# A change to a kernel

A Trainium2 kernel in Tile. Each change is traced through the code before it is run; then its result is given, and at the end why.

## The inputs

From the reference program:

~~~python
D_MODEL = 1024
BATCH = 1
SEQ = 512
DEPTH = 1
CHUNK = 64
N_META = 16
Q_BLOCK = 128
EPS = 1e-6
GLA_HEADS = 4
GLA_DK = 64
GLA_DV = 128
GLA_GATE_RANK = 16
GLA_TAU = 16.0
GLA_QK = GLA_HEADS * GLA_DK
GLA_VW = GLA_HEADS * GLA_DV
MLA_HEADS = 4
MLA_Q_RANK = 256
MLA_KV_RANK = 128
MLA_NOPE = 128
MLA_ROPE = 64
MLA_V = 128
MLA_OUT = MLA_HEADS * MLA_V
ROPE_BASE = 10000.0
D_MIX = GLA_VW + MLA_OUT
IN_WIDTHS = (GLA_QK, GLA_QK, GLA_VW, GLA_VW, GLA_GATE_RANK, MLA_Q_RANK, MLA_KV_RANK, MLA_ROPE)
D_IN = sum(IN_WIDTHS)
N_GROUPS = 8
EXPERTS_PER_GROUP = 8
N_EXPERTS = N_GROUPS * EXPERTS_PER_GROUP
TOP_K = 2
D_EXPERT = 512
MOE_BLOCK = 128
HG_HEADS = 8
HG_DK = 64
HG_DV = 64
HG_WIDTH = HG_HEADS * HG_DK
CONV_WIDTH = 512
CONV_K = 3
N_BRANCH = 2
PEER_HEADS = 8
PEER_NKEYS = 128
PEER_N = PEER_NKEYS * PEER_NKEYS
PEER_QDIM = 256
PEER_HALF = PEER_QDIM // 2
PEER_TOPK = 16
PEER_BLOCK = 128
IN_SPLITS = [HG_WIDTH] * 4 + [CONV_WIDTH] * 3 + [N_BRANCH * D_MODEL]
def setup_inputs(seed=0):
    out = dict(first_inputs(seed))
    for name, value in second_inputs(seed + 1).items():
        if name != "x":
            out[name + "_2"] = value
    return out
def setup_inputs(seed=0):
    import zlib
    import numpy as np
    out = dict(_drawn_inputs(seed))
    spreads = {}
    factors = {'mla_q_norm': 4.65,
     'mla_kv_norm': 3.791,
     'router_group_b': 11.61,
     'router_expert_b': 12.656,
     'hg_lb_logits_2': 4.142,
     'hg_out_norm_g_2': 12.171,
     'norm_final_g_2': 23.859,
     'gla_b_a': 3.236,
     'gla_out_norm': 6.238,
     'ffn_norm': 3.574,
     'norm_ffn_g_2': 10.805}
    for name, (base, spread) in spreads.items():
        noise = np.random.default_rng([zlib.crc32(name.encode()), seed]).standard_normal(out[name].shape)
        drawn = base * np.exp(spread * noise) if base else spread * noise
        out[name] = __import__('jax').numpy.asarray(drawn.astype(out[name].dtype))
    for name, factor in factors.items():
        out[name] = (out[name] * factor).astype(out[name].dtype)
    return out
~~~

## The kernel

This version passes the check below. Parts that the changes do not touch are left out, as marked.

~~~python
import math
from contextlib import ExitStack
import numpy as np
import concourse.bass as bass
import concourse.tile as tile
from concourse import mybir
from concourse._compat import with_exitstack
FT = mybir.dt.float32
FR = mybir.dt.float32r
BF = mybir.dt.bfloat16
F16 = mybir.dt.float16
I32 = mybir.dt.int32
U32 = mybir.dt.uint32
I8 = mybir.dt.int8
AF = mybir.ActivationFunctionType
OP = mybir.AluOpType
AX = mybir.AxisListType
PS = bass.MemoryType.PSUM
D = 1024
T = 512
NM = 16
L = T + NM
HL = L // 2
EPS = 1e-6
RING = 4
NEG = -1.0e30
_VECS = [("mix_norm", 8), ("gla_b_a", 2), ("gla_out_norm", 4), ("mla_q_norm", 2), ("mla_kv_norm", 1),
# ... lines 28 to 30 left out
VOFF = {}
# ... lines 32 to 35 left out
NV = _o
CONSTS = ["ident", "ones", "chunk_causal", "before", "blk4", "ones64"]
class K:
    pass
def _dbg(k, name, ap):
    if k.dbg is not None and name in k.dbg:
        k.nc.sync.dma_start(k.dbg[name], ap)
def split(k, pool, src, shape, tag, bufs, tags=None):
    nc = k.nc
    th, tl = tags or (tag + "h", tag + "l")
    hi = pool.tile(shape, FR, name=tag + "h", tag=th, bufs=bufs)
    lo = pool.tile(shape, FR, name=tag + "l", tag=tl, bufs=bufs)
    nc.scalar.activation(hi, src, AF.Copy)
    nc.vector.tensor_tensor(lo, src, hi.bitcast(FT), op=OP.subtract)
    return hi, lo
def mm3(k, outs, wh, wl, xh, xl, first=True, last=True):
    nc = k.nc
    kc = wh.shape[1]
    for c in range(kc):
        for n, (w, x) in enumerate(((wh, xh), (wh, xl), (wl, xh))):
            for o, s in outs:
                nc.tensor.matmul(o, w[:, c, :], x[:, c, s], start=first and c == 0 and n == 0,
                                 stop=last and c == kc - 1 and n == 2)
def phase_a(k):
    tc, nc, I = k.tc, k.nc, k.I
# ... lines 61 to 63 left out
    with ExitStack() as ctx:
        sb = ctx.enter_context(tc.tile_pool(name="a_sb", bufs=1, reuse_waits="tile"))
        wk = ctx.enter_context(tc.tile_pool(name="a_wk", bufs=2, reuse_waits="tile"))
        pools = ctx.enter_context(ExitStack())
        ps = pools.enter_context(tc.tile_pool(name="a_ps", bufs=2, reuse_waits="tile", space=PS))
        def pm(n=1, parts=128):
            if n == 1:
                t = ps.tile([128, 512], FT, name="mm", tag="mm", bufs=4)
            else:
                t = ps.tile([128, 2, 512], FT, name="uu", tag="uu", bufs=2)
            return t
        gain = lambda n, c: k.vecs[:, VOFF[n] + c:VOFF[n] + c + 1]
        xg = [sb.tile([128, 8, L], FR, name=f"xg{i}", tag="big", bufs=2) for i in range(2)]
        xh, xl = xg
        rstd = sb.tile([128, L], FT, name="rstd")
        pss = pm(2)
        rope = sb.tile([128, 2, L], FT, name="rope")
        nc.scalar.dma_start(rope, I["rope"])
        wa2 = sb.tile([80, 256], FT, name="wa2")
        nc.scalar.dma_start(wa2[64:80], I["w_a2"])
        rmask = sb.tile([128, L], FT, name="rmask")
# ... lines 85 to 87 left out
        mrow = sb.tile([1, 128], BF, name="mrow")
        nc.gpsimd.memset(mrow[:, 0:64], 1.0)
        nc.gpsimd.memset(mrow[:, 64:128], 0.0)
        nrow = sb.tile([1, 64], BF, name="nrow")
        nc.gpsimd.memset(nrow, NEG)
        for c in range(8):
# ... lines 94 to 97 left out
            sq = wk.tile([128, L], FT, name="sq", tag="t528", bufs=5)
# ... lines 99 to 104 left out
        rcol = sb.tile([128, 5], FT, name="rcol")
# ... lines 106 to 110 left out
        def wunit(w, c0, M, kc=8):
            return split(k, wk, w[:, :, c0:c0 + M], [128, kc, M], f"w{kc}", 2)
        def evac(dst, p, s=None):
            if s is None:
                nc.vector.tensor_tensor(dst.rearrange("p (a b) -> p a b", a=2), p[:dst.shape[0], :, :HL],
                                        r2[:dst.shape[0]], op=OP.mult)
            else:
                nc.vector.tensor_tensor(dst, p, rstd[:, s], op=OP.mult)
        def unit528(w, c0, M, dst):
            wh, wl = wunit(w, c0, M)
            p = pm(2)
            mm3(k, [(p[:M, i, :HL], s) for i, s in enumerate(halves)], wh, wl, xh, xl)
            evac(dst, p)
        def unit512(w, c0, dst):
            wh, wl = wunit(w, c0, 128)
            p = pm()
            mm3(k, [(p, X0)], wh, wl, xh, xl)
            evac(dst, p, X0)
        w = k.load(I["w_in0"], [128, 8, 208])
        X = sb.tile([80, L], FT, name="X")
        unit528(w, 128, 80, X)
        kv = sb.tile([128, L], FT, name="kv", tag="s2")
        unit528(w, 0, 128, kv)
        w = k.load(I["w_ink"], [128, 8, 256])
        kq = sb.tile([128, 4, L], FT, name="kq", tag="s10")
# ... lines 136 to 140 left out
        b = sb.tile([128, 2, L], FT, name="b", tag="s4")
        for c in range(2):
# ... lines 143 to 146 left out
            xa = wk.tile([128, L], FT, name="xa", tag="t528", bufs=5)
            e = wk.tile([128, L], FT, name="e", tag="t528", bufs=5)
            la = wk.tile([128, L], FT, name="la", tag="t528", bufs=5)
# ... lines 150 to 157 left out
        qz = sb.tile([128, 2, T], FT, name="qz")
# ... lines 159 to 164 left out
        dec = sb.tile([128, 2, 8], FT, name="dec")
        ke = sb.tile([128, 2, T], FT, name="ke")
        k2 = sb.tile([128, 2, L], FT, name="k2")
        for c in range(2):
            last = bx(c)[:, :, 63:64]
            nc.scalar.activation(dec[:, c], bx(c)[:, :, 63], AF.Exp, scale=1.0 / 16)
            eb = wk.tile([128, T], FT, name="eb", tag="t528", bufs=5)
            en = wk.tile([128, T], FT, name="en", tag="t528", bufs=5)
            el = wk.tile([128, L], FT, name="el", tag="t528", bufs=5)
# ... lines 174 to 184 left out
        vz = sb.tile([128, 5, 512], FT, name="vz")
# ... lines 186 to 197 left out
        def latent(z, n, cols, norm):
# ... lines 199 to 201 left out
            for c in range(kc):
                sq = wk.tile([128, L], FT, name="sq2", tag="t528", bufs=5)
# ... lines 204 to 206 left out
            rs = wk.tile([128, L], FT, name="rs", tag="t528", bufs=5)
# ... lines 208 to 213 left out
            hl = sb.tile([128, 2, kc, cols], FR, name=norm, tag="s5" if kc == 1 else "s8")
            hi, lo = hl[:, 0], hl[:, 1]
            for c in range(kc):
                y = wk.tile([128, L], FT, name="y", tag="t528", bufs=5)[:, :cols]
# ... lines 218 to 225 left out
        sr = sb.tile([128, 4, T], FT, name="sr")
# ... lines 227 to 233 left out
        qkn = sb.tile([128, 8, L], FT, name="qkn", tag="big", bufs=2)
# ... lines 235 to 240 left out
        vm = sb.tile([128, 5, 512], FT, name="vm", tag="s10")
# ... lines 242 to 249 left out
        qr = sb.tile([128, 2, T], FT, name="qr", tag="s4")
        for u in range(8):
# ... lines 252 to 260 left out
            else:
                t = wk.tile([128, T], FT, name="t", tag="t528", bufs=5)
                nc.vector.tensor_tensor(t, p, rope[:, 1, X0], op=OP.mult)
                nc.vector.tensor_tensor(qr[:, u - 6], qr[:, u - 6], t, op=OP.add)
        kr = sb.tile([128, L], FT, name="kr", tag="s2")
        t = wk.tile([128, L], FT, name="ts", tag="t528", bufs=5)
# ... lines 267 to 272 left out
        k2t = sb.tile([128, 5, 256], FT, name="k2t", tag="s5")
# ... lines 274 to 279 left out
        S = sb.tile([128, 2, 8, 128], FT, name="S", tag="s8")
# ... lines 281 to 294 left out
        Y = sb.tile([128, 8, T], FT, name="Y", tag="big", bufs=2)
        def gla(h):
# ... lines 297 to 302 left out
            att = wk.tile([128, 4, 128], FT, name="att", tag="t528", bufs=5)
# ... lines 304 to 313 left out
            sq = wk.tile([128, T], FT, name="sqo", tag="t528", bufs=5)
# ... lines 315 to 317 left out
            rs = wk.tile([128, T], FT, name="rso", tag="t528", bufs=5)
            nc.scalar.activation(rs, p2, AF.Sqrt, scale=1.0 / 128, bias=k.eps)
            nc.vector.reciprocal(rs, rs)
            y = wk.tile([128, T], FT, name="yo", tag="t528", bufs=5)
# ... lines 322 to 324 left out
        def mla_scores(h, j):
            a, c = h % 2, h // 2
            rows = slice(64 * a, 64 * a + 64)
            N = NM + 128 * (j + 1)
# ... lines 329 to 342 left out
            mx = wk.tile([128, 4], FT, name="mx", bufs=4)
            nc.vector.tensor_reduce(mx[:, 0:1], src, axis=AX.XY, op=OP.max, negate=True)
            nc.vector.tensor_scalar(mx[:, 1:2], mx[:, 0:1], scale, None, op0=OP.mult)
            P = wk.tile([128, L], FT, name="P", tag="P", bufs=3)
# ... lines 347 to 352 left out
        def mla_out(h, j, P, po):
# ... lines 354 to 358 left out
            PT = wk.tile([128, 5, 128], FT, name="PT", tag="PT", bufs=2)
# ... lines 360 to 366 left out
        for h in range(4):
            Ps = {0: mla_scores(h, 0)}
            gla(h)
            po = ps.tile([128, 512], FT, name="mm", tag="mm", bufs=4)
# ... lines 371 to 377 left out
        ps8 = ctx.enter_context(tc.tile_pool(name="a_ps8", bufs=1, reuse_waits="tile", space=PS))
        po = [ps8.tile([128, 512], FT, name=f"po{u}") for u in range(8)]
# ... lines 380 to 391 left out
def group_sums(k, p, c, sq, w=None):
    g = 32 * (c % 4)
    w = k.ones[:, 0:32] if w is None else w.to_broadcast([128, 32])
    k.nc.tensor.matmul(p[g:g + 32], w, sq, start=c < 4, stop=c >= 4, skip_group_check=True)
def group_cols(k, s, out):
    for j in range(T // 128):
        k.nc.tensor.matmul(out[:, j:j + 1], s[:, 128 * j:128 * j + 128], k.pick, start=True, stop=True)
def col_rsqrt(k, pool, v, tag):
    nc = k.nc
    tt, ts = nc.vector.tensor_tensor, nc.vector.tensor_scalar
    y, t = (pool.tile(list(v.shape), FT, name=f"{tag}{i}", bufs=1) for i in "yt")
    nc.scalar.activation(y, v, AF.Sqrt)
    nc.vector.reciprocal(y, y)
    tt(t, y, y, op=OP.mult)
    tt(t, t, v, op=OP.mult)
    ts(t, t, -0.5, 1.5, op0=OP.mult, op1=OP.add)
    tt(y, y, t, op=OP.mult)
    return y
def col_rows(k, p, y):
    for j in range(T // 128):
        k.nc.tensor.matmul(p[:, 128 * j:128 * j + 128], y[:, j:j + 1].to_broadcast([128, 128]), k.ident,
                           start=True, stop=True)
def token_rstd(k, wk, ps, x, n, out, tag="sq"):
    nc = k.nc
    p = ps()
    for c in range(len(x)):
        sq = wk.tile([128, T], FT, name="sq", tag=tag, bufs=3)
        nc.scalar.activation(sq, x[c], AF.Square)
        nc.tensor.matmul(p, k.ones, sq, start=c == 0, stop=c == len(x) - 1)
    nc.scalar.activation(out, p, AF.Sqrt, scale=1.0 / n, bias=k.eps)
    nc.vector.reciprocal(out, out)
def phase_b(k):
    tc, nc, I = k.tc, k.nc, k.I
    G, E = 16, 64
    gain = lambda n, c: k.vecs[:, VOFF[n] + c:VOFF[n] + c + 1]
    hx = k.hT[:, :, NM:]
    with ExitStack() as ctx:
        sb = ctx.enter_context(tc.tile_pool(name="b_sb", bufs=1, reuse_waits="tile"))
        wk = ctx.enter_context(tc.tile_pool(name="b_wk", bufs=2, reuse_waits="tile"))
        ps = ctx.enter_context(tc.tile_pool(name="b_ps", bufs=1, reuse_waits="tile", space=PS))
        k.ring2 = (ctx.enter_context(tc.tile_pool(name="b_ring", bufs=10, reuse_waits="tile")), 10)
        def pm(tag="m", bufs=2):
            return ps.tile([128, 512], FT, name="p" + tag, tag=tag, bufs=bufs)
        iof = sb.tile([128, 64], FT, name="iof")
        nc.gpsimd.iota(iof, pattern=[[1, 64]], base=0, channel_multiplier=0, allow_small_or_imprecise_dtypes=True)
        tid = sb.tile([128, 1], FT, name="tid")
        nc.gpsimd.iota(tid, pattern=[[1, 1]], base=1, channel_multiplier=1, allow_small_or_imprecise_dtypes=True)
        io1 = sb.tile([128, T], FT, name="io1")
        nc.gpsimd.iota(io1, pattern=[[1, T]], base=1, channel_multiplier=0, allow_small_or_imprecise_dtypes=True)
        onb = sb.tile([128, 128], BF, name="onb")
        nc.vector.tensor_copy(onb, k.ones)
        trb = sb.tile([128, 128], BF, name="trb")
        nc.vector.tensor_copy(trb, k.before)
        wr = sb.tile([128, 8, 72], FT, name="wr", tag="wr")
        nc.scalar.dma_start(wr, I["w_router"])
        rb = sb.tile([128, 72], FT, name="rb")
        nc.scalar.dma_start(rb, I["router_bias"])
        tt, ts, stt = nc.vector.tensor_tensor, nc.vector.tensor_scalar, nc.vector.scalar_tensor_tensor
        act = nc.scalar.activation
        gb = k.vecs[:, VOFF["ffn_norm"]:VOFF["ffn_norm"] + 8, None].to_broadcast([128, 8, 72])
        tt(wr, wr, gb, op=OP.mult)
        sums = pm("g", 1)
        lgp = [pm(tag) for tag in "xxoo"]
        for n, tag in enumerate(("xs", "xs", "yh", "yl")):
            sq = wk.tile([128, 2, T], FT, name="sq", tag=tag, bufs=1 + (tag == "xs"))
# ... lines 457 to 459 left out
        flat = lambda name, dt=FT: wk.tile([128, T], dt, name=name, tag="u", bufs=8)
# ... lines 461 to 464 left out
        v = sb.tile([128, 4], FT, name="v")
        ts(v, pt[:, 0:4], 1.0 / D, EPS, op0=OP.mult, op1=OP.add)
        rstd = col_rsqrt(k, sb, v, "rs")
        u3 = [sb.tile([128, 4, D], BF, name=f"u{n}") for n in range(3)]
        def rows(c4):
            for j in range(4):
                p = pm("m") if c4 or j < 2 else pm("r", 1)
                for c in range(4):
                    nc.tensor.transpose(p[:, 128 * c:128 * c + 128], hx[:, 4 * c4 + c, 128 * j:128 * j + 128], k.ident)
                a, b, c = (u[:, j, 512 * c4:512 * c4 + 512] for u in u3)
                r = flat("r")
                act(a, p, AF.Copy)
                tt(r, p, a, op=OP.subtract)
                act(b, r, AF.Copy)
                nc.gpsimd.tensor_tensor(c, r, b, op=OP.subtract)
# ... lines 480 to 483 left out
        lt = sb.tile([128, 4, 72], FT, name="lt", tag="wr")
# ... lines 485 to 488 left out
        sm = sb.tile([128, 24, 4], FT, name="sm")
        col = lambda i: sm[:, i]
        bc = lambda ap, n: ap[:, :, None].to_broadcast([128, 4, n])
        t8 = sb.tile([128, 4, 8], FT, name="t8")
# ... lines 493 to 495 left out
        tt(t8, gl, bc(col(0), 8), op=OP.is_equal)
        stt(t8, t8, -64.0, io8, op0=OP.mult, op1=OP.add)
        nc.vector.tensor_reduce(col(1), t8, axis=AX.X, op=OP.min)
        ts(col(1), col(1), 64.0, None, op0=OP.add)
        t9 = sb.tile([128, 4, 8], FT, name="t9")
        tt(t9, io8, bc(col(1), 8), op=OP.not_equal)
        ml = sb.tile([128, 4, 64], FT, name="ml")
        m8 = sb.tile([128, 4, 8], FT, name="m8")
        i8 = sb.tile([128, 4, 8], U32, name="i8")
# ... lines 505 to 509 left out
        e12 = sb.tile([128, 4, 2], FT, name="e12")
        nc.vector.tensor_copy(e12, i8[:, :, 0:2])
        o1 = sb.tile([128, 4, 64], FT, name="o1")
        o2 = sb.tile([128, 4, 64], FT, name="o2")
        tt(o1, io64, bc(e12[:, :, 0], 64), op=OP.is_equal)
        tt(o2, io64, bc(e12[:, :, 1], 64), op=OP.is_equal)
        mask = sb.tile([128, 4, 64], BF, name="mask")
        tt(mask, o1, o2, op=OP.add)
# ... lines 518 to 524 left out
        place = sb.tile([128, 4, 64], FT, name="place")
# ... lines 526 to 528 left out
        tt(t8, gl, bc(col(0), 8), op=OP.subtract)
# ... lines 530 to 534 left out
        ts(col(4), col(3), 1.0, None, op0=OP.add)
        nc.vector.reciprocal(col(4), col(4))
        tt(col(5), col(2), col(4), op=OP.mult)
        tt(col(6), col(5), col(3), op=OP.mult)
        tt(o1, o1, bc(col(5), 64), op=OP.mult)
        tt(o2, o2, bc(col(6), 64), op=OP.mult)
        tt(o1, o1, o2, op=OP.add)
        aux = sb.tile([128, 4, G, 17], BF, name="aux")
        rp = sb.tile([128, 3, 4], BF, name="rp")
        rest = sb.tile([128, 4], FT, name="rrest")
# ... lines 545 to 558 left out
        nr = sb.tile([128, 16], FT, name="nr")
        nri = sb.tile([1, 1], I32, name="nri")
# ... lines 561 to 565 left out
        def gather(g, place=place):
            sg = wk.tile([128, 4, 4, 32], BF, name="sg", bufs=2)
            for j in range(4):
                tt(sg[:, j], place[:, j, 4 * g:4 * g + 4, None].to_broadcast([128, 4, 32]), io32, op=OP.is_equal)
            xs = wk.tile([128, 8, 128], FT, name="xs", bufs=2)
            for c4 in range(2):
                p = pm("x", 2)
                for c in range(4):
                    o = slice(512 * c4 + 128 * c, 512 * c4 + 128 * c + 128)
                    for j in range(4):
                        for n, u in enumerate(u3):
                            nc.tensor.matmul(p[:, 128 * c:128 * c + 128], u[:, j, o], sg[:, j],
                                             start=j == 0 and n == 0, stop=j == 3 and n == 2)
                for c in range(4):
                    act(xs[:, 4 * c4 + c], p[:, 128 * c:128 * c + 128], AF.Copy, scale=gain("ffn_norm", 4 * c4 + c))
            pa = pm("m", 2)
            for j in range(4):
                nc.tensor.matmul(pa[:, 0:17], sg[:, j], aux[:, j, g], start=j == 0, stop=j == 3)
            ga = wk.tile([128, 4], FT, name="ga", bufs=2)
            t = wk.tile([128, 17], FT, name="gt", bufs=2)
            nc.vector.tensor_copy(t, pa[:, 0:17])
            t3 = t[:, 0:12].rearrange("p (a b) -> p a b", a=3)
            stt(t3, t3, 1.0, k.blk4[:, None, :].to_broadcast([128, 3, 4]), op0=OP.mult, op1=OP.mult,
                accum_out=ga[:, 0:1])
            tt(ga[:, 2:4], t[:, 12:15:2], t[:, 13:16:2], op=OP.add)
            tt(ga[:, 1:2], ga[:, 3:4], t[:, 16:17], op=OP.add)
            st = flat("st", FR)
            ts(st, io1, ga[:, 2:3], None, op0=OP.is_equal)
            return xs, ga, st
        def experts(g, nxt, after=None, which=None, early=()):
            xs, ga, st = nxt
            pg, pu = pm("g", 1), pm("r", 1)
            for p, n in ((pg, "expert_gate"), (pu, "expert_up")):
                for half in range(2):
                    ws, early = early or [k.load(I[n][4 * g + e, half], [128, 4, 512], which) for e in range(4)], ()
                    for c in range(4):
                        for e in range(4):
                            s = slice(32 * e, 32 * e + 32)
                            nc.tensor.matmul(p[s], xs[:, 4 * half + c, s], ws[e][:, c], start=half == 0 and c == 0,
                                             stop=half == 1 and c == 3, skip_group_check=True)
            hd = flat("hd")
            act(hd, pg, AF.Silu, scale=ga[:, 1:2])
            stt(hd, pu, ga[:, 1:2], hd, op0=OP.mult, op1=OP.mult)
            nxt = None if after is None else gather(after)
            p = pm("m", 2)
            for f in range(4):
                nc.tensor.transpose(p[:, 128 * f:128 * f + 128], hd[:, 128 * f:128 * f + 128], k.ident)
            ht = flat("ht").rearrange("p (a b) -> p a b", a=4)
            act(ht, p.rearrange("p (a b) -> p a b", a=4), AF.Copy)
            pd = [pm("x", 2) for _ in range(2)]
            for half in range(2):
                ws = [k.load(I["expert_down"][4 * g + e, half], [128, 2, 1024], which) for e in range(4)]
                for f in range(2):
                    for n in range(2):
                        for e in range(4):
                            s = slice(32 * e, 32 * e + 32)
                            nc.tensor.matmul(pd[n][s], ht[:, 2 * half + f, s], ws[e][:, f, 512 * n:512 * n + 512],
                                             start=half == 0 and f == 0, stop=half == 1 and f == 1,
                                             skip_group_check=True)
            yh = wk.tile([128, D], FR, name="yh", bufs=1)
            yl = wk.tile([128, D], FR, name="yl", bufs=1)
            for n in range(2):
                o = slice(512 * n, 512 * n + 512)
                nc.scalar.activation(yh[:, o], pd[n], AF.Copy, scale=ga[:, 0:1])
                stt(yl[:, o], pd[n], ga[:, 0:1], yh[:, o].bitcast(FT), op0=OP.mult, op1=OP.subtract)
            for c in range(8):
                p = pm("o", 2)
                nc.tensor.matmul(p, yh[:, 128 * c:128 * c + 128], st, start=True, stop=False)
                nc.tensor.matmul(p, yl[:, 128 * c:128 * c + 128], st, start=False, stop=True)
                tt(hx[:, c], hx[:, c], p, op=OP.add)
            return nxt
        nxt = gather(0)
        for g in range(G - 1):
            nxt = experts(g, nxt, g + 1 if g + 2 < G else None)
        early = [k.load(I["expert_gate"][4 * (G - 1) + e, 0], [128, 4, 512], 1) for e in range(4)]
        _, vals = nc.values_load_multi_w_load_instructions(
            nri[0:1, 0:1], min_val=0, max_val=15,
            skip_runtime_bounds_check_because="an expert holds no more than all 512 tokens")
        rest = sb.tile([128, 4, 64], FT, name="rest", tag="ml")
        nc.vector.tensor_copy(rest, place)
        with tc.For_i(0, vals[0], 1):
            ts(rest, rest, -32.0, None, op0=OP.add)
            for g in range(G):
                experts(g, gather(g, rest), which=2)
# ... lines 650 to 652 left out
LEVELS = (32, 16, 8, 4, 2, 1)
def phase_c(k):
    tc, nc, I = k.tc, k.nc, k.I
    gain = lambda n, c: k.vecs[:, VOFF[n] + c:VOFF[n] + c + 1]
    tt, ts, stt = nc.vector.tensor_tensor, nc.vector.tensor_scalar, nc.vector.scalar_tensor_tensor
    act = nc.scalar.activation
    hx = k.hT[:, :, NM:]
    with ExitStack() as ctx:
        sb = ctx.enter_context(tc.tile_pool(name="c_sb", bufs=1, reuse_waits="tile"))
        wk = ctx.enter_context(tc.tile_pool(name="c_wk", bufs=2, reuse_waits="tile"))
        ps = ctx.enter_context(tc.tile_pool(name="c_ps", bufs=1, reuse_waits="tile", space=PS))
        k.ring2 = (ctx.enter_context(tc.tile_pool(name="c_ring", bufs=2, reuse_waits="tile")), 2)
        hg = ctx.enter_context(ExitStack())
        hp = hg.enter_context(tc.tile_pool(name="c_hg", bufs=2, reuse_waits="tile"))
        def pm(tag="m", bufs=4):
            return ps.tile([128, 512], FT, name="p" + tag, tag=tag, bufs=4)
        def tmp(name, shape=(128, T), dt=FT):
            return wk.tile(list(shape), dt, name=name, tag="t", bufs=5)
        xh, xl = [sb.tile([128, 8, T], FR, name=f"xg{i}", tag="big", bufs=2) for i in range(2)]
        gg = sb.tile([128, 2, 8], FT, name="gg")
# ... lines 673 to 675 left out
        sums = [pm("h") for _ in range(2)]
# ... lines 677 to 688 left out
        rc = sb.tile([128, 3, 4], FT, name="rc")
        ts(rc[:, 0], pt[:, 0:4], 1.0 / D, EPS, op0=OP.mult, op1=OP.add)
        r1 = col_rsqrt(k, sb, rc[:, 0], "ra")
        tt(rc[:, 1], r1, r1, op=OP.mult)
        tt(rc[:, 1], rc[:, 1], pt[:, 4:8], op=OP.mult)
        ts(rc[:, 1], rc[:, 1], 1.0 / D, EPS, op0=OP.mult, op1=OP.add)
        tt(rc[:, 2], col_rsqrt(k, sb, rc[:, 1], "rb"), r1, op=OP.mult)
        r12 = sb.tile([128, 2, T], FT, name="r12")
# ... lines 697 to 702 left out
        for c in range(8):
            stt(hx[:, c], hx[:, c], gain("final_norm", c), p, op0=OP.mult, op1=OP.mult)
        _dbg(k, "x2T", hx)
        lm = sb.tile([128, len(LEVELS), 128], I8, name="lm")
        for i in range(len(LEVELS)):
            t = tmp("lmf")
            nc.scalar.dma_start(t[:, 0:128], I["level_masks"][:, i])
            nc.gpsimd.tensor_copy(lm[:, i], t[:, 0:128])
        rmask = sb.tile([128, T], FT, name="rmask")
        nc.gpsimd.memset(rmask, 1.0)
        nc.gpsimd.memset(rmask.rearrange("p (a b) -> p a b", b=64)[:, :, 0:1], 0.0)
        lb = sb.tile([128, 6, 4], FT, name="lb")
        l0, l1 = (k.vecs[:, VOFF[n]:VOFF[n] + 4] for n in ("lb0", "lb1"))
        tt(lb[:, 0], l0, l1, op=OP.max)
        tt(lb[:, 1], l0, lb[:, 0], op=OP.subtract)
        tt(lb[:, 2], l1, lb[:, 0], op=OP.subtract)
        act(lb[:, 1:3], lb[:, 1:3], AF.Exp)
        tt(lb[:, 3], lb[:, 1], lb[:, 2], op=OP.add)
        nc.vector.reciprocal(lb[:, 3], lb[:, 3])
        tt(lb[:, 4], lb[:, 1], lb[:, 3], op=OP.mult)
        ts(lb[:, 5], lb[:, 4], -1.0, 1.0, op0=OP.mult, op1=OP.add)
        pieces = {}
        def unit(name, i):
            if i % 2 == 0 or (name, i // 2) not in pieces:
                pieces[name, i // 2] = k.load(I["w2_" + name][i // 2], [128, 8, 256])
            w = pieces[name, i // 2]
            if i % 2:
                del pieces[name, i // 2]
            o = 128 * (i % 2)
            wh, wl = split(k, wk, w[:, :, o:o + 128], [128, 8, 128], "w8", 2)
            p = pm()
            mm3(k, [(p, slice(0, T))], wh, wl, xh, xl)
            return p
        v = hp.tile([128, 4, 512], FT, name="v", bufs=1)
# ... lines 737 to 748 left out
        ya = sb.tile([128, 4, T], FT, name="ya")
        yb = sb.tile([128, 4, T], FT, name="yb")
        def hg_in(i):
# ... lines 752 to 757 left out
            z["k"] = hp.tile([128, T], FT, name="k")
            ts(z["k"], f, -1.0, 1.0, op0=OP.mult, op1=OP.add)
            act(f, f, AF.Ln)
            z["b"] = hp.tile([128, T], FT, name="b")
            nc.vector.tensor_tensor_scan(z["b"], rmask, f, 0.0, op0=OP.mult, op1=OP.add)
            p = unit("hq", i)
            z["q"] = hp.tile([128, T], FT, name="q")
# ... lines 765 to 767 left out
            z["g"] = hp.tile([128, T], FT, name="g")
            tt(z["g"], p, r12[:, 0], op=OP.mult)
            act(z["g"], z["g"], AF.Silu)
            return z
        def conv(i):
            p = unit("cc", i)
            a = tmp("cc")
            act(a, p, AF.Copy)
            p = unit("ch", i)
            tt(a, p, a, op=OP.mult)
            tt(a, a, r12[:, 1], op=OP.mult)
            y = yb[:, i]
            ts(y, a, gain("conv2", i), None, op0=OP.mult)
            stt(y[:, 1:], a[:, :T - 1], gain("conv1", i), y[:, 1:], op0=OP.mult, op1=OP.add)
            stt(y[:, 2:], a[:, :T - 2], gain("conv0", i), y[:, 2:], op0=OP.mult, op1=OP.add)
            tt(y, y, r12[:, 0], op=OP.mult)
            p = unit("cb", i)
            tt(y, y, p, op=OP.mult)
        c64 = lambda t: t.rearrange("p (a b) -> p a b", b=64)
        def hg_core(i, z):
            q, kk, b = z["q"], z["k"], z["b"]
            last = c64(b)[:, :, 63:64]
            dec = hp.tile([128, 8], FT, name="dec")
            act(dec, c64(b)[:, :, 63], AF.Exp)
            k2 = hp.tile([128, T], FT, name="k2", bufs=1)
            tt(c64(k2), last.to_broadcast([128, 8, 64]), c64(b), op=OP.subtract)
            act(k2, k2, AF.Exp)
            tt(k2, kk, k2, op=OP.mult)
            qe = hp.tile([128, T], FT, name="qe", bufs=1)
            act(qe, b, AF.Exp)
            stt(qe, q, 0.125, qe, op0=OP.mult, op1=OP.mult)
            p = pm("h", 4)
            for j in range(4):
                nc.tensor.transpose(p[:, 128 * j:128 * j + 128], k2[:, 128 * j:128 * j + 128], k.ident)
            k2t = hp.tile([128, 4, 128], FT, name="k2t", bufs=1)
            act(k2t, p.rearrange("p (a b) -> p a b", a=4), AF.Copy)
            S = hp.tile([128, 8, 128], FT, name="S", bufs=1)
            nc.gpsimd.memset(S, 0.0)
            pz = [pm("h", 4), pm("h", 4)]
            cols = slice(128 * i, 128 * i + 128)
            for c in (0, 2, 4, 6, 1, 3, 5):
                r = slice(64 * (c % 2), 64 * (c % 2) + 64)
                nc.tensor.matmul(pz[c % 2][:, c // 2 * 128:c // 2 * 128 + 128], k2t[r, c // 2], v[r, c // 2, cols],
                                 start=True, stop=True)
            for c in range(7):
                for a in range(2):
                    r = slice(64 * a, 64 * a + 64)
                    pc = pz[c % 2][r, c // 2 * 128 + 64 * a:c // 2 * 128 + 64 * a + 64]
                    if c == 0:
                        nc.vector.tensor_copy(S[r, 1, r], pc)
                    else:
                        stt(S[r, c + 1, r], S[r, c, r], dec[r, c:c + 1], pc, op0=OP.mult, op1=OP.add)
            acc = [hp.tile([128, 4, 128], FT, name=f"acc{a}", bufs=1) for a in range(2)]
            def scores(kx, qx):
                ps = [pm("h", 4) for _ in range(2)]
                for j in range(4):
                    s = slice(128 * j, 128 * j + 128)
                    for a, p in enumerate(ps):
                        r = slice(64 * a, 64 * a + 64)
                        nc.tensor.matmul(p[:, s], kx[r, s], qx[r, s], start=True, stop=True)
                return [p.rearrange("p (a b) -> p a b", a=4) for p in ps]
            for a, p in enumerate(scores(kk, q)):
                stt(acc[a], p, 0.125, k.ident[:, None, :].to_broadcast([128, 4, 128]), op0=OP.mult, op1=OP.mult)
            for n, m in enumerate(LEVELS):
                w = lambda t: t.rearrange("p (a b) -> p a b", b=2 * m)
                bb = w(b)
                ref = bb[:, :, m - 1:m].to_broadcast([128, T // (2 * m), m])
                d = hp.tile([128, T], FT, name="d")
                tt(w(d)[:, :, 0:m], ref, bb[:, :, 0:m], op=OP.subtract)
                tt(w(d)[:, :, m:], bb[:, :, m:], ref, op=OP.subtract)
                act(d, d, AF.Exp)
                kx = hp.tile([128, T], FT, name="kx")
                qx = hp.tile([128, T], FT, name="qx")
                nc.gpsimd.memset(w(kx)[:, :, m:], 0.0)
                nc.gpsimd.memset(w(qx)[:, :, 0:m], 0.0)
                tt(w(kx)[:, :, 0:m], w(kk)[:, :, 0:m], w(d)[:, :, 0:m], op=OP.mult)
                stt(w(qx)[:, :, m:], w(q)[:, :, m:], 0.125, w(d)[:, :, m:], op0=OP.mult, op1=OP.mult)
                for a, p in enumerate(scores(kx, qx)):
                    nc.vector.copy_predicated(acc[a], lm[:, n, None, :].to_broadcast([128, 4, 128]), p)
            po = pm("h", 4)
            for j in range(4):
                for a in range(2):
                    nc.tensor.matmul(po[64 * a:64 * a + 64, 128 * j:128 * j + 128],
                                     v[:, j, 128 * i + 64 * a:128 * i + 64 * a + 64], acc[a][:, j], start=True,
                                     stop=False, skip_group_check=True)
                for c in (2 * j, 2 * j + 1):
                    if c:
                        s = slice(64 * c, 64 * c + 64)
                        nc.tensor.matmul(po[:, s], S[:, c], qe[:, s], start=False, stop=True, skip_group_check=True)
            sq = tmp("sq2")
            act(sq, po, AF.Square)
            p2 = pm("h", 4)
            nc.tensor.matmul(p2, k.ones64, sq, start=True, stop=True)
            rs = tmp("rs2")
            act(rs, p2, AF.Sqrt, scale=1.0 / 64, bias=k.eps)
            nc.vector.reciprocal(rs, rs)
            tt(rs, po, rs, op=OP.mult)
            stt(ya[:, i], rs, gain("hg_out_norm_g_2", i), z["g"], op0=OP.mult, op1=OP.mult)
        z = hg_in(0)
        for i in range(4):
            zn = hg_in(i + 1) if i < 3 else None
            hg_core(i, z)
            conv(i)
# ... lines 871 to 874 left out
        mp = ctx.enter_context(tc.tile_pool(name="c_mp", bufs=1, reuse_waits="tile"))
        ah, al, bh, bl = (mp.tile([128, 4, T], FR, name=n) for n in ("ah", "al", "bh", "bl"))
        m = mp.tile([128, 8, T], FT, name="m")
# ... lines 878 to 881 left out
        def branch(name, u, h, l):
            if u % 4 == 0:
                pieces[name] = k.load(I["w2_" + name][u // 4], [128, 4, 512])
            o = 128 * (u % 4)
            wh, wl = split(k, wk, pieces[name][:, :, o:o + 128], [128, 4, 128], "w8", 2)
            p = pm("h", 4)
            mm3(k, [(p, slice(0, T))], wh, wl, h, l)
            return p
# ... lines 890 to 898 left out
        mh, ml = [sb.tile([128, 8, T], FR, name=f"m{i}", tag="big", bufs=2) for i in range(2)]
# ... lines 900 to 912 left out
def phase_d(k):
    tc, nc, I = k.tc, k.nc, k.I
    gain = lambda n, c: k.vecs[:, VOFF[n] + c:VOFF[n] + c + 1]
    tt, ts, stt = nc.vector.tensor_tensor, nc.vector.tensor_scalar, nc.vector.scalar_tensor_tensor
    act = nc.scalar.activation
    hx = k.hT[:, :, NM:]
    NJ, JG, TB, ND, NB = 128, 4, 32, 384, 3
    NG = ND // TB
    G0 = 12
    with ExitStack() as ctx:
        dr = ctx.enter_context(tc.tile_pool(name="d_dram", bufs=1, space=bass.MemoryType.DRAM))
        sb = ctx.enter_context(tc.tile_pool(name="d_sb", bufs=1, reuse_waits="tile"))
        wk = ctx.enter_context(tc.tile_pool(name="d_wk", bufs=2, reuse_waits="tile"))
        pg = ctx.enter_context(tc.tile_pool(name="d_pg", bufs=2, reuse_waits="tile", space=PS))
        early = ctx.enter_context(ExitStack())
        ep = early.enter_context(tc.tile_pool(name="d_ep", bufs=1, reuse_waits="tile"))
        ps = early.enter_context(tc.tile_pool(name="d_ps", bufs=1, reuse_waits="tile", space=PS))
        def pm(tag="a", bufs=3):
            return (pg if tag == "g" else ps).tile([128, 512], FT, name="p" + tag, tag=tag, bufs=bufs)
        def tmp(name, n=T):
            return wk.tile([128, T], FT, name=name, tag="t", bufs=5)[:, :n]
        ek = ep.tile([128, 3584], FT, name="ek", tag="gs", bufs=2)
# ... lines 935 to 938 left out
        el = ep.tile([128, 4096], FT, name="el", tag="gs", bufs=2)
# ... lines 940 to 945 left out
        ioe = ep.tile([128, 128, 8], F16, name="ioe")
# ... lines 947 to 950 left out
        xh, xl = [sb.tile([128, 8, T], FR, name=f"xg{i}") for i in range(2)]
        ht = sb.tile([128, D], FT, name="ht")
# ... lines 953 to 961 left out
        gdr = dr.tile([NG, 128, NJ, TB], FT, name="gdr")
        stage = {}
        pieces = {}
        def u_chunk(j, dst):
            if j % 2 == 0:
                pieces["u"] = k.load(I["peer_u"][j // 2], [128, 2, 1024])
            w = pieces["u"][:, j % 2].rearrange("p (a b) -> p a b", a=8)
            with tc.high_priority(100):
                wh, wl = split(k, wk, w, [128, 8, 128], "w8", 3)
            pace[0] = wh[:, 0, 0:1].bitcast(FT)
            p = pm()
            mm3(k, [(p[:, :ND], slice(0, ND))], wh, wl, xh, xl)
            act(dst, p[:, :ND], AF.Gelu)
        def top16(vals, src, idx, n):
            nc.vector.max(vals[:, 0:8], src)
            nc.vector.max_index(idx[:, 0:8], vals[:, 0:8], src)
            r = ep.tile([128, 128], FT, name="rep", tag="rep", bufs=2)[:, :n]
            nc.vector.match_replace(r, vals[:, 0:8], src, -3.0e38)
            nc.vector.max(vals[:, 8:16], r)
            nc.vector.max_index(idx[:, 8:16], vals[:, 8:16], r)
        ia = sb.tile([128, 128], I32, name="ia")
        ib = sb.tile([128, 128], I32, name="ib")
        gg = sb.tile([128, 128], FT, name="gg")
        hk = ep.tile([128, 4, ND], F16, name="hk")
        def first(h):
            w = k.load(I["peer_wq"][h], [128, 8, 256])
            for side in range(2):
# ... lines 989 to 997 left out
                ix = ep.tile([128, 4, 16], U32, name="ix", bufs=2)
# ... lines 999 to 1001 left out
        def second(j):
            top = ep.tile([128, 8, 16], FT, name="top", bufs=2)
            pos = ep.tile([128, 8, 16], U32, name="pos", bufs=2)
# ... lines 1005 to 1012 left out
            sm = ep.tile([128, 8], FT, name="sm", bufs=2)
# ... lines 1014 to 1020 left out
            px = ep.tile([128, 4, 128], U32, name="px", bufs=1)
# ... lines 1022 to 1026 left out
            pxf = ep.tile([128, 4, 128], F16, name="pxf", bufs=1)
            nc.vector.tensor_copy(pxf, px)
            ts(pxf[:, 2], pxf[:, 2], -12.0, None, op0=OP.add)
            pm64 = ep.tile([128, 128], I8, name="pm64", bufs=1)
# ... lines 1031 to 1033 left out
            res = ep.tile([128, 2, 128], FT, name="res", bufs=2)
# ... lines 1035 to 1046 left out
            if j == NB:
                nc.vector.tensor_copy(gg, gt)
                n = ep.tile([128, 128], FT, name="nn", bufs=1)
# ... lines 1050 to 1053 left out
            else:
# ... lines 1055 to 1059 left out
                g = ep.tile([128, 128], FT, name="g15", bufs=1)
# ... lines 1061 to 1064 left out
        def gates():
            for tb in range(NG):
                gs = ep.tile([128, NJ, TB], FT, name="gs", tag="gs", bufs=2)
                for t8 in range(TB // 8):
                    t0 = tb * TB + 8 * t8
                    c = lambda n: hk[:, n, None, t0:t0 + 8].to_broadcast([128, 128, 8])
                    o1, o2, o3 = (ep.tile([128, 128, 8], F16, name=f"o{n}", bufs=2) for n in range(3))
# ... lines 1072 to 1087 left out
        def residual(po, j):
            for c in range(8):
                nc.tensor.matmul(po[c // 4][:, 128 * (c % 4):128 * (c % 4) + 128], hx[:, c, 128 * j:128 * j + 128],
                                 k.ident, start=False, stop=False, skip_group_check=True)
        def paced_rows():
            r = sb.tile([128, D], FT, name="rows", bufs=4)
            nc.gpsimd.tensor_copy(r[:, 0:1], pace[0])
            return r
        wt = sb.tile([128, 4, 32], FT, name="wt")
        def gathered_u():
            dots = sb.tile([128, 128], FT, name="dots")
# ... lines 1099 to 1109 left out
        def gathered_v():
            zz = [sb.tile([128, 4, 32], FT, name=f"zz{i}") for i in range(4)]
# ... lines 1112 to 1134 left out
        def pull(g, n):
            for _ in range(n):
                if next(g, 0) == 0:
                    return False
            return True
        def routing():
            for j in (NB, 0, 1, 2):
                yield from second(j)
            yield from gates()
# ... lines 1144 to 1146 left out
        for n in range(NJ):
            if n % JG == 0:
                st = stage[n // JG] = dr.tile([128, JG, ND], FT, name=f"st{n // JG}")
# ... lines 1150 to 1158 left out
        lp = ctx.enter_context(tc.tile_pool(name="d_lp", bufs=2, reuse_waits="tile"))
        po = ctx.enter_context(tc.tile_pool(name="d_po", bufs=1, reuse_waits="tile", space=PS))
        for j in range(NB):
            out[j] = [po.tile([128, 512], FT, name=f"o{j}{i}") for i in range(2)]
        ga = gathered_v()
        for g in range(NJ // JG):
            g4 = lp.tile([128, NG, JG, TB], FT, name="g4", bufs=2)
            nc.scalar.dma_start(g4, gdr[:, :, JG * g:JG * g + JG].rearrange("b p j t -> p b j t"))
            gl = lp.tile([128, JG, ND], FT, name="gl", bufs=2)
            nc.scalar.dma_start(gl, stage[g])
            for j in range(JG):
# ... lines 1170 to 1173 left out
                W = tmp("W", ND)
# ... lines 1175 to 1190 left out
        gain_row = sb.tile([128, D], FT, name="ht")
        nc.scalar.dma_start(gain_row, I["final_gain"])
        for j in [NB] + list(range(NB)):
            x = sb.tile([128, D], FT, name="rows", bufs=4)
            y = sb.tile([128, D], FT, name="rows", bufs=4)
            ss = lp.tile([128, 4], FT, name="ss", bufs=4)
# ... lines 1197 to 1206 left out
def body(ctx, tc, I, out, dbg=None, phases="abcd"):
    nc = tc.nc
    k = K()
    k.tc, k.nc, k.I, k.out, k.dbg = tc, nc, I, out, dbg
    cp = ctx.enter_context(tc.tile_pool(name="consts", bufs=1))
    rg = ctx.enter_context(tc.tile_pool(name="ring", bufs=RING))
    k.ring2, k.nload = (None, 0), 0
    def load(src, shape, which=None):
        three = len(src.shape) == 3
        pool, n2 = k.ring2
        k.nload += 1
        pool = rg if which == 1 or which is None and k.nload % (RING + n2) >= n2 else pool
        t = pool.tile([128, 2048], FT, name="w", tag="w")
        n = math.prod(shape[1:])
        v = t[:, :n]
        v3 = v.rearrange("p (a b) -> p a b", a=shape[1]) if len(shape) == 3 else v
        nc.sync.dma_start(v3 if three else v, src)
        return v3
    k.load = load
    k.hT = cp.tile([128, 8, L], FT, name="hT")
    k.vecs = cp.tile([128, NV], FT, name="vecs")
# ... lines 1228 to 1230 left out
    cst = cp.tile([128, len(CONSTS), 128], FT, name="cst")
    nc.scalar.dma_start(cst, I["consts"])
    k.ident, k.ones, k.cmask, k.before, blk4, k.ones64 = (cst[:, i] for i in range(len(CONSTS)))
    k.blk4, k.pick = blk4[:, 0:4], blk4[:, 4:5]
    k.eps = cp.tile([128, 1], FT, name="eps")
# ... lines 1236 to 1244 left out
def _fm(w):
    kk, n = w.shape
    return w.reshape(kk // 128, 128, n).transpose(1, 0, 2)
def _pieces(w, n=256):
    return np.ascontiguousarray(np.stack([_fm(w[:, i:i + n]).reshape(128, -1) for i in range(0, w.shape[1], n)]))
def _kpieces(w, kc=2):
    n = w.shape[1]
    return np.ascontiguousarray(w.reshape(-1, kc, 128, n).transpose(0, 2, 1, 3).reshape(-1, 128, kc * n))
def layout(inp):
    g = lambda n: np.asarray(inp[n])
    A = {}
# ... lines 1256 to 1267 left out
    idx = np.arange(128)
# ... lines 1269 to 1279 left out
    q, kk, v, r, al, ql, kvl, kr = np.split(w, np.cumsum([256, 256, 512, 512, 16, 256, 128]), axis=1)
    flat = lambda a: np.ascontiguousarray(_fm(a).reshape(128, -1))
    A["w_in0"] = flat(np.concatenate([kvl, kr, al], axis=1))
    A["w_ink"], A["w_inq"], A["w_inql"] = flat(kk), flat(q), flat(ql)
    A["w_inv"] = np.ascontiguousarray(np.stack([_fm(v[512 * i:512 * i + 512]).reshape(128, -1) for i in range(2)]))
    A["w_inr"] = _pieces(r)
    A["w_a2"] = np.ascontiguousarray(g("gla_w_a2")[0])
    wq = g("mla_w_qb")[0].reshape(256, 4, 192)
    nope, ro = wq[:, :, :128], wq[:, :, 128:]
    sw = np.concatenate([ro[:, :, 32:], ro[:, :, :32]], axis=2)
    A["w_qb"] = flat(np.concatenate([nope.reshape(256, 512), ro.reshape(256, 256), sw.reshape(256, 256)], axis=1))
    wkv = g("mla_w_kvb")[0].reshape(128, 4, 256)
    A["w_kvb"] = flat(np.concatenate([wkv[:, :, :128].reshape(128, 512), wkv[:, :, 128:].reshape(128, 512)], axis=1))
    A["w_out"] = _kpieces(g("w_out")[0])
    A["w_router"] = np.ascontiguousarray(_fm(np.concatenate([g("router_group_w")[0], g("router_expert_w")[0]], axis=1)))
    for n, kc in (("gate", 4), ("up", 4), ("down", 2)):
        w = g("expert_w_" + n)[0]
        e, kk, nn = w.shape
        A["expert_" + n] = np.ascontiguousarray(
            w.reshape(e, 2, kc, 128, nn).transpose(0, 1, 3, 2, 4)).reshape(e, 2, 128, kc * nn)
    s_, t_ = idx[:, None], idx[None, :]
    A["level_masks"] = np.ascontiguousarray(np.stack(
        [(s_ // (2 * m) == t_ // (2 * m)) & (s_ % (2 * m) < m) & (t_ % (2 * m) >= m) for m in LEVELS],
# ... lines 1303 to 1311 left out
    A["peer_wq"] = _pieces(g("peer_w_query_2")[0])
    A["peer_keys"] = np.ascontiguousarray(
        np.stack([g("peer_keys1_2")[0], g("peer_keys2_2")[0]], axis=1).reshape(16, 128, 128).transpose(2, 0, 1))
    A["peer_u"] = np.ascontiguousarray(
        g("peer_u_2")[0].reshape(128, 64, 2, 8, 128).transpose(1, 4, 2, 3, 0)).reshape(64, 128, 2048)
    A["peer_v"] = np.ascontiguousarray(g("peer_v_2")[0])
    A["final_gain"] = np.ascontiguousarray(np.broadcast_to(g("norm_final_g_2").reshape(1, D), (128, D)))
    A["peer_u_rows"] = np.ascontiguousarray(g("peer_u_2")[0])
    return A
def kernel(**inputs):
# ... lines 1322 to 1324 left out
    arrays, I = {}, {}
    for n, a in layout(inputs).items():
        arrays["in_" + n] = a
        I[n] = nc.dram_tensor("in_" + n, a.shape, mybir.dt.from_np(a.dtype), kind="ExternalInput").ap()
    out = nc.dram_tensor("out_0", (T, D), FT, kind="ExternalOutput").ap()
# ... lines 1330 to 1334 left out
~~~

## The check

Each version is built for the chip and then run in the instruction-level simulator with its race detector on. The run must end, and the outputs must be finite and agree with the reference within bounds. A version can fail by a data race, a semaphore race, a deadlock, NaN or inf, wrong values, a read of memory that it has not written, or a refusal by the build. The simulator fills memory that was never written with NaN and refuses most reads of bytes that still belong to an earlier tile. Tile gives a tile its slot at its first write; tiles of one tag take their slots in the order in which the code first writes them, while other ready work may be reordered; a deadlock over slots is found when the kernel is built.

## Change 1, to the kernel above

~~~diff
--- before.py
+++ after.py
@@ -650,7 +650,7 @@
         experts(G - 1, gather(G - 1), early=early)
     k.ring2 = (None, 0)
     _dbg(k, "h2T", hx)
-LEVELS = (32, 16, 8, 4, 2, 1)
+LEVELS = (4, 8, 16, 32)
 def phase_c(k):
     tc, nc, I = k.tc, k.nc, k.I
     gain = lambda n, c: k.vecs[:, VOFF[n] + c:VOFF[n] + c + 1]
@@ -703,11 +703,10 @@
         for c in range(8):
             stt(hx[:, c], hx[:, c], gain("final_norm", c), p, op0=OP.mult, op1=OP.mult)
         _dbg(k, "x2T", hx)
-        lm = sb.tile([128, len(LEVELS), 128], I8, name="lm")
-        for i in range(len(LEVELS)):
-            t = tmp("lmf")
-            nc.scalar.dma_start(t[:, 0:128], I["level_masks"][:, i])
-            nc.gpsimd.tensor_copy(lm[:, i], t[:, 0:128])
+        lm = sb.tile([128, 64 * len(LEVELS) + 128], I8, name="lm")
+        t = tmp("lmf")
+        nc.scalar.dma_start(t[:, :lm.shape[1]], I["level_masks"])
+        nc.gpsimd.tensor_copy(lm, t[:, :lm.shape[1]])
         rmask = sb.tile([128, T], FT, name="rmask")
         nc.gpsimd.memset(rmask, 1.0)
         nc.gpsimd.memset(rmask.rearrange("p (a b) -> p a b", b=64)[:, :, 0:1], 0.0)
@@ -784,6 +783,11 @@
             p = unit("cb", i)
             tt(y, y, p, op=OP.mult)
         c64 = lambda t: t.rearrange("p (a b) -> p a b", b=64)
+        acc = [hp.tile([128, 4, 128], FT, name=f"acc{a}", bufs=1) for a in range(2)]
+        near = [hp.tile([128, T], FT, name=f"near{r}", bufs=1) for r in (1, 2, 3)]
+        far = [hp.tile([128, T], FT, name=f"far{r}", bufs=1) for r in range(2)]
+        for t in (*acc, *near[:2], *far):
+            nc.gpsimd.memset(t, 0.0)
         def hg_core(i, z):
             q, kk, b = z["q"], z["k"], z["b"]
             last = c64(b)[:, :, 63:64]
@@ -817,17 +821,32 @@
                         nc.vector.tensor_copy(S[r, 1, r], pc)
                     else:
                         stt(S[r, c + 1, r], S[r, c, r], dec[r, c:c + 1], pc, op0=OP.mult, op1=OP.add)
-            acc = [hp.tile([128, 4, 128], FT, name=f"acc{a}", bufs=1) for a in range(2)]
-            def scores(kx, qx):
+            def scores(kx, qx, b, t0, t1, mask):
+                n = 128 // b * (t1 - t0)
                 ps = [pm("h", 4) for _ in range(2)]
+                w = lambda t: t.rearrange("p (x y) -> p x y", y=b)[:, :, t0:t1]
                 for j in range(4):
                     s = slice(128 * j, 128 * j + 128)
                     for a, p in enumerate(ps):
                         r = slice(64 * a, 64 * a + 64)
-                        nc.tensor.matmul(p[:, s], kx[r, s], qx[r, s], start=True, stop=True)
-                return [p.rearrange("p (a b) -> p a b", a=4) for p in ps]
-            for a, p in enumerate(scores(kk, q)):
-                stt(acc[a], p, 0.125, k.ident[:, None, :].to_broadcast([128, 4, 128]), op0=OP.mult, op1=OP.mult)
+                        nc.tensor.matmul(p[:, n * j:n * j + n], kx[r, s], w(qx[:, s])[r], start=True, stop=True)
+                mask = mask.rearrange("p (x y) -> p x y", y=t1 - t0)[:, None].to_broadcast([128, 4, 128 // b, t1 - t0])
+                for a, p in enumerate(ps):
+                    nc.vector.copy_predicated(acc[a].rearrange("p g (x y) -> p g x y", y=b)[:, :, :, t0:t1], mask,
+                                              p[:, 0:4 * n].rearrange("p (g x y) -> p g x y", g=4, y=t1 - t0))
+            q8 = hp.tile([128, T], FT, name="q8", bufs=1)
+            ts(q8, q, 0.125, None, op0=OP.mult)
+            w4 = lambda t: t.rearrange("p (a b) -> p a b", b=4)
+            for r in range(4):
+                kx = near[r - 1] if r else kk
+                if r:
+                    d = hp.tile([128, T], FT, name="d")
+                    tt(w4(d)[:, :, 0:r], w4(b)[:, :, r:r + 1].to_broadcast([128, T // 4, r]), w4(b)[:, :, 0:r],
+                       op=OP.subtract)
+                    act(w4(d)[:, :, 0:r], w4(d)[:, :, 0:r], AF.Exp)
+                    tt(w4(kx)[:, :, 0:r], w4(kk)[:, :, 0:r], w4(d)[:, :, 0:r], op=OP.mult)
+                    nc.gpsimd.tensor_copy(w4(kx)[:, :, r:r + 1], w4(kk)[:, :, r:r + 1])
+                scores(kx, q8, 4, r, r + 1, lm[:, 32 * r:32 * r + 32])
             for n, m in enumerate(LEVELS):
                 w = lambda t: t.rearrange("p (a b) -> p a b", b=2 * m)
                 bb = w(b)
@@ -836,14 +855,10 @@
                 tt(w(d)[:, :, 0:m], ref, bb[:, :, 0:m], op=OP.subtract)
                 tt(w(d)[:, :, m:], bb[:, :, m:], ref, op=OP.subtract)
                 act(d, d, AF.Exp)
-                kx = hp.tile([128, T], FT, name="kx")
-                qx = hp.tile([128, T], FT, name="qx")
-                nc.gpsimd.memset(w(kx)[:, :, m:], 0.0)
-                nc.gpsimd.memset(w(qx)[:, :, 0:m], 0.0)
+                kx, qx = far[n % 2], hp.tile([128, T], FT, name="qx")
                 tt(w(kx)[:, :, 0:m], w(kk)[:, :, 0:m], w(d)[:, :, 0:m], op=OP.mult)
-                stt(w(qx)[:, :, m:], w(q)[:, :, m:], 0.125, w(d)[:, :, m:], op0=OP.mult, op1=OP.mult)
-                for a, p in enumerate(scores(kx, qx)):
-                    nc.vector.copy_predicated(acc[a], lm[:, n, None, :].to_broadcast([128, 4, 128]), p)
+                tt(w(qx)[:, :, m:], w(q8)[:, :, m:], w(d)[:, :, m:], op=OP.mult)
+                scores(kx, qx, 2 * m, m, 2 * m, lm[:, 128 + 64 * n:192 + 64 * n])
             po = pm("h", 4)
             for j in range(4):
                 for a in range(2):
@@ -1298,8 +1313,9 @@
         A["expert_" + n] = np.ascontiguousarray(
             w.reshape(e, 2, kc, 128, nn).transpose(0, 1, 3, 2, 4)).reshape(e, 2, 128, kc * nn)
     s_, t_ = idx[:, None], idx[None, :]
-    A["level_masks"] = np.ascontiguousarray(np.stack(
-        [(s_ // (2 * m) == t_ // (2 * m)) & (s_ % (2 * m) < m) & (t_ % (2 * m) >= m) for m in LEVELS],
+    A["level_masks"] = np.ascontiguousarray(np.concatenate(
+        [((s_ // 4 == t_ // 4) & (s_ <= t_))[:, r::4] for r in range(4)]
+        + [((s_ // (2 * m) == t_ // (2 * m)) & (s_ % (2 * m) < m))[:, idx % (2 * m) >= m] for m in LEVELS],
         axis=1).astype(np.float32))
     w = g("w_in_2")[0]
     for n, a, b in (("hq", 0, 512), ("hf", 512, 1024), ("hg", 1536, 2048), ("cb", 2048, 2560), ("cc", 2560, 3072),
~~~

### Trace

1. The hunks in order.
- `LEVELS` goes from six levels to `(4, 8, 16, 32)`.
- `lm` becomes a flat I8 tile [128, 64·4+128 = 384], loaded by one DMA into a `tmp("lmf")` tile (tag "t") and one GpSimd copy.
- `acc` (2 × [128,4,128]), `near` (3 × [128,512]) and `far` (2 × [128,512]) are allocated in `hp` once, outside `hg_core`. A memset loop covers `(*acc, *near[:2], *far)`.
- `scores` takes `b, t0, t1, mask`, writes packed columns of two PSUM tiles of tag "h", and does the `copy_predicated` into `acc`. A new tile `q8` appears, and a loop r = 0..3 fills `near[r-1]` through tile `d`.
- In the level loop `kx` is `far[n % 2]`; the two memsets of `kx` and `qx` are gone; `qx` is made from `q8`.
- `layout` builds `level_masks` by concatenation.

2. Mask shape. Each `[:, r::4]` piece is 128 × 32, four make 128 columns. Each level piece keeps columns with `idx % (2*m) >= m`, 64 of them, four make 256. The total 384 equals `lm.shape[1]` and fits in the 512 columns of `t`. Slices: `lm[:, 32*r:32*r+32]` spans 0..127; `lm[:, 128+64*n:192+64*n]` spans 128..191 for n = 0 and 320..383 for n = 3. All are in range and written by the copy.

3. Does the decomposition cover each pair once? The near pass r handles query columns t with t % 4 = r and keys s in the same 4-block with s ≤ t. Level m = 4 handles s in the first half, t in the second half of an 8-block, and so on up to m = 32 for 64-blocks. Every s ≤ t within a 64-chunk is hit. In level m the mask column y-index runs over t with t % 2m ≥ m, the same order as `w(...)[:, :, t0:t1]` with t0 = m, t1 = 2m. Masked-out entries of `acc` keep the zero from the single memset, and the masked-in set is the same for every i, so each head pair overwrites the previous one. The values of `acc` close correctly on that count.

4. `scores` shapes. Near: b = 4, t1−t0 = 1, n = 32; `p[:, 32j:32j+32]`, moving operand `w(qx[:, s])[r]` is [64, 32, 1] with step 4; 4n = 128 columns read back, all written. Far: n = 128/(2m)·m = 64, 256 columns written and read. The local `r` in `scores` does not disturb the caller's `r`. The two row tiles (partitions 0..63 and 64..127) write `ps[0]` and `ps[1]`, separate tiles and so separate banks; the Trainium skill's page "PSUM — Partial Sum Buffer" says different row tiles must not write one bank together, and the split by `a` keeps them apart. `copy_predicated` has one PSUM input, a partition dim plus three free dims, and `lm` and `acc` both start at partition 0.

5. Tag "h" slots (bufs 4). `pz` takes two, released once `S` is built; each `scores` call takes two and releases them after its own copies; `po` and `p2` follow. `po` is held while `p2` is allocated, but no more than two of these tiles are needed together, and there are four slots. Tag "d" (two slots) is used three times per call in the near loop, each read right after writing.

6. Who writes `kx` before the matmul reads `kx[r, s]`, all 128 columns of each block? For r = 0, `kk` is fully written. For r = 1, `near[0]`: column 0 of each 4-block by the `tt`, column 1 by the GpSimd copy, columns 2 and 3 only by the memset, which `near[:2]` includes. For r = 2, `near[1]`: columns 0..1, 2, and column 3 by the memset. For r = 3, `near[2]` is not in the memset loop. Is a column left unwritten? `w4(kx)[:, :, 0:3]` writes columns 0, 1, 2 and `w4(kx)[:, :, 3:4]` writes column 3. All four columns are written, so the omission is harmless.

7. `far` without per-level memsets. n = 0 (m = 4) writes columns 0..3 of each 8-block of `far[0]`; n = 1 (m = 8) writes 0..7 of each 16-block of `far[1]`; n = 2 writes 0..15 of each 32-block of `far[0]`, with 16..19 and 24..27 holding level-4 values; n = 3 writes 0..31 of each 64-block of `far[1]`. Stale columns become output partitions s with s % 2m ≥ m, which the mask drops. They are finite: zero, or `kk` times an exponential of a difference of the cumulative log-gate that is at most 0, since `ref − bb[0:m]` and `bb[m:] − ref` subtract an earlier sum from a later one. The near case `b[r] − b[0:r]` has the same sign. Cross-block products are bounded factors too, so no inf arises.

8. `qx` lost its memset of `[0:m]`. The matmul now reads only `[:, :, m:2m]`, exactly the columns `tt(w(qx)[:, :, m:], ...)` wrote. In the near loop `d` is written and read only at `[:, :, 0:r]`. Neither reads bytes of an earlier tile.

9. Ordering. The removed memsets carried no explicit waits. The `tt` and the GpSimd copy write disjoint columns of one tile; the matmul's reads and the next trip's writes are tile dependencies that Tile tracks. The reuse of `acc` across i is a write after the `po` matmuls' reads on the same tile.

10. Space in `hp`, per partition. Removed: `kx` 2 × 2048 = 4096 bytes. Added: `near` 6144, `far` 4096, `q8` 2048, total 12288. Net +8192; `lm` shrinks from 768 to 384. Phase c with `hp` open, in KiB: `hT` 16.5, `cst` 3, ring 32, c_ring 16; `sb` big 32, `r12` 4, `rmask` 2, `ya`+`yb` 16; `wk` t 10, w8h+w8l 16; `hp` v 8, k/b/q/g 16, k2/qe/k2t 6, S 4, acc 4, d 4, qx 4, new 12. The sum is about 205.5, within 5 KiB of the about 208 KiB that the Trainium skill's page "SBUF — State Buffer" gives as usable.

11. In bytes: 16896 + 3072 + 32768 + 16384 = 69120; 32768 + 4096 + 2048 + 16384 + 384 = 55680; 10240 + 16384 = 26624; 8192 + 16384 + 6144 + 4096 + 4096 + 4096 + 4096 + 12288 = 59392. Sum 210816. Small tiles: `gg` 64, `rc` 64, four `col_rsqrt` tiles 128, `lb` 96, `dec` 64, `eps` 32, about 450, giving about 211270; `vecs` has an unprinted width. Roughly 1.7 KiB remain before `vecs`. The lines of `hg_in` that make `f` and the `NV` count are left out; the printed tiles fit.

12. Weighing. No unwritten read, ordering fault or wrong index was found. The riskiest new access is the full-width read of `near[2]`, closed by the `0:r` write and `tensor_copy(w4(kx)[:, :, r:r + 1], ...)` at r = 3. The remaining risk is the narrow SBUF margin, which would show as a build refusal. The forecast is a pass.

Verdict before the run: it passes the check (chance of passing: 70 in 100).

### Result

The version passed the check.

## Why change 1 passed

A near version failed with a data race:

~~~text
PsumBankConflict: PSUM bank conflict (core 0): PE WRITE(ph_13028) and the earlier PE WRITE(ph_13028) both use PSUM bank 0, partitions 0-31, and nothing orders them: the earlier instruction is PE instruction #6560 and engine PE is only synchronized with PE instructions through #6542. PSUM collision: two Tensor Engine matmuls from different row tiles (stationary operands at SBUF partitions 0 and 64, tiling mode 64x128) write the same PSUM bank quadrant (partitions 0-127 and 0-127) without ordering. The PE array runs different row tiles of one tiling mode concurrently; on trn2 this is NRT error 1004 (PSUM_COLLISION) at 4 or more fp32 columns per matmul and silently wrong sums at 1-2 columns.
[cut]
~~~

From that version to this one (the hunks that bear on the fault; 2 others are left out):

~~~diff
--- before.py
+++ after.py
@@ -824,16 +824,15 @@
             def scores(kx, qx, b, t0, t1, mask):
                 n = 128 // b * (t1 - t0)
-                p = pm("h", 4)
+                ps = [pm("h", 4) for _ in range(2)]
                 w = lambda t: t.rearrange("p (x y) -> p x y", y=b)[:, :, t0:t1]
-                for a in range(2):
-                    r = slice(64 * a, 64 * a + 64)
-                    for j in range(4):
-                        s = slice(128 * j, 128 * j + 128)
-                        o = (4 * a + j) * n
-                        nc.tensor.matmul(p[:, o:o + n], kx[r, s], w(qx[:, s])[r], start=True, stop=True)
-                g = [128, 8, 128 // b, t1 - t0]
-                nc.vector.copy_predicated(acc.rearrange("p g (x y) -> p g x y", y=b)[:, :, :, t0:t1],
-                                          mask.rearrange("p (x y) -> p x y", y=t1 - t0)[:, None].to_broadcast(g),
-                                          p[:, 0:8 * n].rearrange("p (g x y) -> p g x y", g=8, y=t1 - t0))
+                for j in range(4):
+                    s = slice(128 * j, 128 * j + 128)
+                    for a, p in enumerate(ps):
+                        r = slice(64 * a, 64 * a + 64)
+                        nc.tensor.matmul(p[:, n * j:n * j + n], kx[r, s], w(qx[:, s])[r], start=True, stop=True)
+                mask = mask.rearrange("p (x y) -> p x y", y=t1 - t0)[:, None].to_broadcast([128, 4, 128 // b, t1 - t0])
+                for a, p in enumerate(ps):
+                    nc.vector.copy_predicated(acc[a].rearrange("p g (x y) -> p g x y", y=b)[:, :, :, t0:t1], mask,
+                                              p[:, 0:4 * n].rearrange("p (g x y) -> p g x y", g=4, y=t1 - t0))
             q8 = hp.tile([128, T], FT, name="q8", bufs=1)
             ts(q8, q, 0.125, None, op0=OP.mult)
~~~

The change rewrites `scores`, and its packed outputs made a single bank look sufficient: `n` is 32 or 64, so both row halves need at most 8 × 64 = 512 fp32 columns, one bank. The near version did that, with `p = pm("h", 4)` and `o = (4 * a + j) * n`. Its matmuls take the stationary operand `kx[r, s]` from partitions 0..63 and then 64..127, two row tiles, and both write partitions 0..127 of one bank. The message names this: stationary operands at SBUF partitions 0 and 64, tiling mode 64x128, one tile `ph_13028`; the pair is an `a = 0` and an `a = 1` matmul of `scores`, the only printed lines that write one tile of tag `h` from both row tiles. The rule is in the message and in the Trainium skill's page "PSUM — Partial Sum Buffer": different row tiles of one tiling mode may not write one bank quadrant without ordering, and software must keep them apart; here disjoint columns did not help. At 32 or 64 columns per matmul the message puts the chip's outcome at error 1004.

The passing version has the same matmul operands, protected by `ps = [pm("h", 4) for _ in range(2)]`: `a = 0` writes `ps[0]`, `a = 1` writes `ps[1]`, both live at once, so in separate banks. The passing version was not run on a chip.

The trace in hindsight. Step 4 decided it, by placing the two row tiles in `ps[0]` and `ps[1]`. One phrase in step 7 is false: "subtract an earlier sum from a later one" does not hold for column `m − 1` of `ref − bb[0:m]`, where `ref` is that same column; the difference is 0 and the factor 1, so the bound of at most 0 stands. The sums 69120, 55680, 26624, 59392 and 210816 recount correctly. Steps 7, 10 and 11 rested on left-out lines (the making of `f` in `hg_in`, the width of `vecs`). The pass settles the SBUF margin, the full write of `near[2]`, and finite values for these inputs.

To carry over. When a change narrows matmul outputs so that several fit in one PSUM bank, check the start partition of each stationary operand: matmuls of one tiling mode from different row tiles must not write the same PSUM bank quadrant without ordering, even when their columns are disjoint; separate PSUM tiles keep them apart.
